# A change to a kernel

A Trainium2 kernel in Tile. Each change is traced through the code before it is run; then its result is given, and at the end why.

## The inputs

From the reference program:

~~~python
D_MODEL = 1024
BATCH = 1
SEQ = 128
DEPTH = 2
DEC_BATCH = 1
DEC_SEQ = 512
PAST_LEN = 128
GRID_W = 64
EPS = 1e-6
MLA_HEADS = 8
MLA_NOPE = 64
MLA_ROPE = 32
MLA_QK = MLA_NOPE + MLA_ROPE
MLA_V = 64
MLA_Q_RANK = 384
MLA_KV_RANK = 256
MLA_WIDTH = MLA_HEADS * MLA_V
ROPE_THETA = 10000.0
ATTN_BLOCK = 128
GDN_HEADS = 4
GDN_DK = 128
GDN_DV = 128
GDN_KW = GDN_HEADS * GDN_DK
GDN_VW = GDN_HEADS * GDN_DV
GDN_CHUNK = 64
CONV_W = 5
CM_GROUPS = 4
CM_CHUNK = 128
CM_WIDTH = 512
CM_GW = CM_WIDTH // CM_GROUPS
N_BRANCH = 3
BRANCH_W = 512
SPLIT_SIZES = (MLA_Q_RANK, MLA_KV_RANK, MLA_ROPE, MLA_WIDTH,
               2 * GDN_KW + GDN_VW, 2 * GDN_HEADS, 2 * GDN_HEADS, GDN_VW,
               CM_WIDTH, CM_WIDTH, CM_WIDTH, N_BRANCH * D_MODEL)
D_IN = sum(SPLIT_SIZES)
kernel_name = "hybrid_mla_gdn_chunkmlp_prefix_diffusion_step"
~~~

The reference program's inputs, by name, type and shape:

~~~text
x_prompt: float32 [1, 128, 1024]
x_sample: float32 [1, 512, 1024]
cache_ckv: float32 [1, 2, 128, 256]
cache_krope: float32 [1, 2, 128, 32]
state_gdn: float32 [1, 2, 2, 4, 128, 128]
c: float32 [1, 1024]
c_ctx: float32 [1024]
norm_g: float32 [2, 1024]
w_mod: float32 [2, 1024, 3072]
b_mod: float32 [2, 3072]
w_in: float32 [2, 1024, 7856]
q_a_norm: float32 [2, 384]
w_uq: float32 [2, 384, 768]
kv_a_norm: float32 [2, 256]
w_ukv: float32 [2, 256, 1024]
q_norm: float32 [2, 96]
k_norm: float32 [2, 96]
conv_w: float32 [2, 5, 1536]
a_log: float32 [2, 2, 4]
dt_bias: float32 [2, 2, 4]
gdn_onorm: float32 [2, 128]
cm_ln_g: float32 [2, 512]
cm_ln_b: float32 [2, 512]
w_s: float32 [2, 4, 128, 128]
b_s: float32 [2, 4, 128]
w_branch: float32 [2, 3, 512, 1024]
w_o: float32 [2, 1024, 1024]
~~~

## The kernel

This version passes the check below. Parts that the changes do not touch are left out, as marked.

~~~python
from contextlib import ExitStack
import concourse.bass as bass
import concourse.tile as tile
from concourse import mybir
from concourse._compat import with_exitstack
F32 = mybir.dt.float32
F32R = mybir.dt.float32r
I32 = mybir.dt.int32
AF = mybir.ActivationFunctionType
ALU = mybir.AluOpType
AX = mybir.AxisListType
PSUM = bass.MemoryType.PSUM
P = 128
NT = 640
NL = 512
HF = 320
KM = 8
DEPTH = 2
NB = {"G": 13, "V": 3, "qkv": 6, "C": 5, "D": 8, "ld": 1, "th": 4, "iv": 7, "Q": 8, "R": 12, "raw": 3, "hi": 3, "lo": 3}
EPS = 1e-6
HP = 100000
QK_SCALE = 96.0 ** -0.5
GELU_C = 0.7978845608028654
GELU_A = 0.044715
B_CQ, B_CKV, B_ZA, B_QKV, B_ZB, B_CU, B_CV, B_ZC, B_GL = 0, 3, 5, 9, 21, 25, 29, 33, 37
BLOCK_COLS = (
# ... lines 27 to 39 left out
def trunk_kernel(ctx: ExitStack, tc: tile.TileContext, a, o, depth=DEPTH, dump=None):
    nc = tc.nc
    V, S, G, PE = nc.vector, nc.scalar, nc.gpsimd, nc.tensor
    const = ctx.enter_context(tc.tile_pool(name="const", bufs=1))
    lay = ctx.enter_context(tc.tile_pool(name="lay", bufs=2))
    sb = ctx.enter_context(tc.tile_pool(name="sb", bufs=2))
    ps = ctx.enter_context(tc.tile_pool(name="ps", bufs=2, space=PSUM))
    uid = [0]
    def T(shape, tag, dt=F32, bufs=None, pool=None):
        uid[0] += 1
        kw = {} if bufs is None else {"bufs": bufs}
        return (pool or sb).tile(shape, dt, tag=tag, name=f"{tag}_{uid[0]}", **kw)
    def pdense():
        return T([P, 512], "dn", pool=ps, bufs=2)
    def pnorm():
        return T([P, 512], "p2", pool=ps, bufs=2)
    def p1():
        return T([P, 512], "mm", pool=ps, bufs=2)
    def p2():
        return T([P, 1024], "p2", pool=ps, bufs=2)
    def X(tag, shape, dt=F32):
        return T(shape, tag, dt, bufs=NB[tag])
    def rsqrt(v, y, w):
        V.tensor_scalar(w.bitcast(I32), v.bitcast(I32), 1, None, ALU.logical_shift_right)
        V.tensor_scalar(y.bitcast(I32), w.bitcast(I32), -1.0, float(0x5F3759DF), ALU.mult, ALU.add)
        for _ in range(3):
            V.tensor_tensor(w, v, y, ALU.mult)
            V.scalar_tensor_tensor(w, w, -0.5, y, ALU.mult, ALU.mult)
            V.scalar_tensor_tensor(y, w, 1.5, y, ALU.add, ALU.mult)
        return y
    def R(shape):
        return X("R", shape)
    def dbg(name, t):
        if dump and name in dump:
            nc.sync.dma_start(dump[name], t)
    def cload(name, shape):
        t = T(shape, "c_" + name, pool=const)
        nc.sync.dma_start(t, a[name])
        return t
    cc = cload("cc", [P, KM, 2])
    sel = cload("sel", [P, 2])
    ident = cload("ident", [P, P])
    dram = ctx.enter_context(tc.tile_pool(name="dram", bufs=1, space=bass.MemoryType.DRAM))
    xt = [None] * KM
    xsrc = [a["xT"][:, k, :] for k in range(KM)]
    masks = T([P, 5, P], "c_masks", pool=const)
    LE, GE, GT, LT, ONE = range(5)
    m01 = T([P, 2], "c_m01", pool=const)
    i16 = T([P, 16], "c_i16", pool=const)
    msk16 = T([P, 2, 32], "c_msk16", pool=const)
    cos = T([P, 6, 32], "c_cos", pool=const)
    sin = T([P, 6, 32], "c_sin", pool=const)
    s32 = T([P, KM, 32], "c_s32", pool=const)
    V.memset(s32, 0.0)
    cth = T([P, KM, 2], "c_cth", pool=const)
    S.activation(cth, cc, AF.Tanh, scale=0.5)
    V.scalar_tensor_tensor(cth, cth, 1.0, cc, ALU.add, ALU.mult)
    V.tensor_scalar(s32[:, :, 0:2], cth, 0.5, None, ALU.mult)
    def wload(src):
        w = X("raw", [P, 512])
        nc.sync.dma_start(w[:, 0 : src.shape[1]], src)
        return w
    def split_w(w, hi, lo):
        S.copy(hi, w)
        V.tensor_tensor(lo, w, hi, ALU.subtract)
    def wsplit(src, m=P):
        n = src.shape[1]
        w, hi, lo = wload(src), X("hi", [P, 512], F32R), X("lo", [P, 512], F32R)
        with tc.high_priority(HP):
            split_w(w[:, 0:n], hi[:, 0:n], lo[:, 0:n])
        return [(hi[:, c : c + m], lo[:, c : c + m]) for c in range(0, n, m)]
    def mm3(out, ah, al, bh, bl, start, stop):
        PE.matmul(out, ah, bh, start=start, stop=False)
        PE.matmul(out, ah, bl, start=False, stop=False)
        PE.matmul(out, al, bh, start=False, stop=stop)
    def dense(wk, xh, xl, evac, m=P):
        for hf in range(2):
            acc = pdense()
            cs = slice(hf * HF, hf * HF + HF)
            for k, (wh, wl) in enumerate(wk):
                mm3(acc[0:m, 0:HF], wh, wl, xh[k][:, cs], xl[k][:, cs], k == 0, k == len(wk) - 1)
            with tc.high_priority(HP):
                evac(acc[0:m, 0:HF], hf * HF, hf * HF + HF)
    class Mod:
        def __init__(self, l):
            self.l = l
            self.bm = T([P, 24], "bmod", pool=lay)
            nc.sync.dma_start(self.bm, a["b_mod"][l])
            self.ng = T([P, KM], "normg", pool=lay)
            nc.sync.dma_start(self.ng, a["norm_g"][l])
            self.raw = T([P, 24, 2], "mod", pool=lay)
            self.sc = T([P, KM, 2], "scale", pool=lay)
            self.gate = T([P, KM, 2], "gate", pool=lay)
        def block(self, j, tag="raw"):
            acc = pdense()
            for hf in range(2):
                w = X(tag, [P, 4, P])
                nc.sync.dma_start(w, a["w_mod"][self.l, j, hf])
                for q in range(4):
                    PE.matmul(acc[32 * q : 32 * q + 32, 0:P], s32[:, 4 * hf + q, :], w[:, q, :], start=(hf == 0), stop=(hf == 1), tile_position=(0, 32 * q))
            rows = X("Q", [P, P])
            S.copy(rows, acc[:, 0:P])
            pm = pdense()
            PE.matmul(pm[:, 0:2], rows, sel, start=True, stop=True)
            m = self.raw[:, j, :]
            S.activation(m, pm[:, 0:2], AF.Identity, bias=self.bm[:, j : j + 1])
            k = j % 8
            if j // 8 == 1:
                V.tensor_scalar(self.sc[:, k, :], m, 1.0, self.ng[:, k : k + 1], ALU.add, ALU.mult)
            if j // 8 == 2:
                V.tensor_scalar(self.gate[:, k, :], m, 0.25, None, ALU.mult)
    STREAMS = ((0, NL, 0), (NL, NT, 1))
    def norm_add(pn, k):
        sq = X("C", [P, NT])
        S.activation(sq, xt[k], AF.Square)
        for t in range(5):
            PE.matmul(pn[:, 8 * t : 8 * t + 1], sq[:, t * P : (t + 1) * P], masks[:, ONE, 0:1], start=(k == 0 and t == 0), stop=(k == KM - 1), skip_group_check=True)
    def make_h(pn, md):
        var, rstd = R([P, 5]), R([P, 5])
        V.tensor_scalar(var, pn[:, 0:40].rearrange("p (a b) -> p a b", b=8)[:, :, 0], 1.0 / 1024, EPS, ALU.mult, ALU.add)
        rsqrt(var, rstd, R([P, 5]))
        prs = p2()
        for t in range(5):
            PE.matmul(prs[:, t * P : (t + 1) * P], rstd[:, t : t + 1].broadcast_to([P, P]), ident, start=True, stop=True)
        hh, hl = [], []
        for k in range(KM):
            n = X("qkv", [P, NT])
            hi = T([P, NT], f"hh{k}", F32R, bufs=1)
            lo = T([P, NT], f"hl{k}", F32R, bufs=1)
            for c0, c1, s in STREAMS:
                V.scalar_tensor_tensor(n[:, c0:c1], xt[k][:, c0:c1], md.sc[:, k, s : s + 1], prs[:, c0:c1], ALU.mult, ALU.mult)
                S.activation(hi[:, c0:c1], n[:, c0:c1], AF.Identity, bias=md.raw[:, k, s : s + 1])
                V.scalar_tensor_tensor(lo[:, c0:c1], n[:, c0:c1], md.raw[:, k, s : s + 1], hi[:, c0:c1], ALU.add, ALU.subtract)
            hh.append(hi)
            hl.append(lo)
        return hh, hl
    def tanh2(psrc, tag="th"):
        t = X("th", [P, HF])
        S.activation(t, psrc, AF.Tanh, scale=0.5)
        return t
    def split2(f):
        hi = X("D", [P, NT], F32R)
        S.copy(hi, f)
        lo = X("D", [P, NT], F32R)
        V.tensor_tensor(lo, f, hi, ALU.subtract)
        return hi, lo
    def spill(t):
        uid[0] += 1
        d_ = dram.tile([P, NT], F32, tag=f"sp{uid[0]}", name=f"sp{uid[0]}")
        nc.sync.dma_start(d_, t)
        return d_
    def layer(l, md, hh, hl, fill):
        K = Kern()
        def lvec(name, shape, src=None):
            t = T(shape, "l_" + name, pool=lay)
            nc.sync.dma_start(t, a[name][l] if src is None else src)
            return t
        def win(b, evac):
            dense(wsplit(a["w_in"][l, b, 0]) + wsplit(a["w_in"][l, b, 1]), hh, hl, evac)
        smallT = X("C", [48, NT])
        dense(wsplit(a["w_small"][l], 48), hh, hl, lambda acc, c0, c1: V.tensor_copy(smallT[:, c0:c1], acc), m=48)
        pt = p1()
        for t in range(5):
            PE.transpose(pt[:, 48 * t : 48 * t + 48], smallT[:, t * P : (t + 1) * P], ident[0:48, 0:48])
        tok = T([P, 5, 48], "tok", bufs=1)
        V.tensor_copy(tok, pt[:, 0:240].rearrange("p (a b) -> p a b", b=48))
        nc.sync.dma_start(o["new_krope"][l], tok[:, 4, 0:32])
        alog = lvec("a_log", [P, 8], a["a_log"][l].partition_broadcast(P))
        dtb = lvec("dt_bias", [P, 8], a["dt_bias"][l].partition_broadcast(P))
        nea = T([P, 8], "nea", bufs=1)
        S.activation(nea, alog, AF.Exp)
        V.tensor_scalar(nea, nea, -1.0, None, ALU.mult)
        bc58 = lambda v: v.unsqueeze(1).broadcast_to([P, 5, 8])
        xa = T([P, 5, 8], "g_xa", bufs=1)
        V.tensor_tensor(xa, tok[:, :, 32:40], bc58(dtb), ALU.add)
        ya = T([P, 5, 8], "g_ya", bufs=1)
        S.activation(ya, xa, AF.Abs)
        S.activation(ya, ya, AF.Exp, scale=-1.0)
        za = T([P, 5, 8], "g_za", bufs=1)
        V.tensor_scalar(za, ya, 2.0, None, ALU.add)
        V.reciprocal(za, za)
        V.tensor_tensor(za, za, ya, ALU.mult)
        z2 = T([P, 5, 8], "g_z2", bufs=1)
        V.tensor_tensor(z2, za, za, ALU.mult)
        acc = T([P, 5, 8], "g_acc", bufs=1)
        V.tensor_scalar(acc, z2, 2.0 / 17, 2.0 / 15, ALU.mult, ALU.add)
        for n in (13, 11, 9, 7, 5, 3, 1):
            V.tensor_tensor(acc, acc, z2, ALU.mult)
            V.tensor_scalar(acc, acc, 2.0 / n, None, ALU.add)
        V.tensor_tensor(acc, acc, za, ALU.mult)
        V.tensor_scalar(xa, xa, 0.0, None, ALU.max)
        V.tensor_tensor(acc, acc, xa, ALU.add)
        g = T([P, 5, 8], "g_g", bufs=1)
        V.tensor_tensor(g, acc, bc58(nea), ALU.mult)
        beta = T([P, 5, 8], "g_beta", bufs=1)
        S.activation(beta, tok[:, :, 40:48], AF.Exp, scale=-1.0)
        V.tensor_scalar(beta, beta, 1.0, None, ALU.add)
        V.reciprocal(beta, beta)
        gflat = g.rearrange("p a b -> p (a b)")
        pg = p1()
        for j, m in enumerate((LE, GE, GT, LT, ONE)):
            PE.matmul(pg[:, 40 * j : 40 * j + 40], masks[:, m, :], gflat, start=True, stop=True)
        E = T([P, 5, 5, 8], "g_E", bufs=1)
        S.activation(E.rearrange("p a b c -> p (a b c)"), pg[:, 0:200], AF.Exp)
        nE = T([P, 2, 5, 8], "g_nE", bufs=1)
        V.tensor_scalar(nE, E[:, 0:2], -1.0, None, ALU.mult)
        dbg(f"E{l}", E)
        dbg(f"beta{l}", beta)
        convw = lvec("conv_w", [P, 12, 5])
        onorm = lvec("gdn_onorm", [P, 1])
        def conv_block(j, outs):
            buf = X("C", [P, NT + 8])
            G.memset(buf[:, 0:2], 0.0)
            G.memset(buf[:, 514:518], 0.0)
            G.memset(buf[:, 646:648], 0.0)
            def evac(acc, c0, c1):
                if c0 == 0:
                    S.copy(buf[:, 2:322], acc)
                else:
                    S.copy(buf[:, 322:514], acc[:, 0:192])
                    S.copy(buf[:, 518:646], acc[:, 192:320])
            win(B_QKV + j, evac)
            cv = X("C", [P, 644])
            S.activation(cv, buf[:, 0:644], AF.Copy, scale=convw[:, j, 0:1])
            for w in range(1, 5):
                V.scalar_tensor_tensor(cv, buf[:, w : w + 644], convw[:, j, w : w + 1], cv, ALU.mult, ALU.add)
            th = X("C", [P, 644])
            S.activation(th, cv, AF.Tanh, scale=0.5)
            V.scalar_tensor_tensor(outs[0], th[:, 0:512], 1.0, cv[:, 0:512], ALU.add, ALU.mult)
            V.scalar_tensor_tensor(outs[1], th[:, 516:644], 1.0, cv[:, 516:644], ALU.add, ALU.mult)
        brB = []
        def qkv_head(h):
            out = []
            for j in (h, 4 + h, 8 + h):
                t = X("qkv", [P, 5, P])
                conv_block(j, (t[:, 0:4, :], t[:, 4, :]))
                out.append(t)
            return out
        def gdn_head(h, qT, kT, vT):
            gx = [X("G", [P, 5, P]), X("G", [P, 5, P])]
            for d in range(2):
                for t in range(5):
# ... lines 282 to 317 left out
            at = [X("G", [P, 5, P]), X("G", [P, 5, P])]
            v5 = lambda p_: p_[:, 0:640].rearrange("p (a b) -> p a b", b=P)
            pgq, pgk = p2(), p2()
            for t in range(5):
# ... lines 322 to 329 left out
            Y = inverse(Bc, br2)
# ... lines 331 to 343 left out
            def vnew(d, t, rp):
                pvn = p1()
                PE.matmul(pvn[:, 0:P], Y[d][:, t, :], rp, start=True, stop=True)
                S.activation(vn[d][:, t, :], pvn[:, 0:P], AF.Copy, scale=br2[:, d, t : t + 1])
                if t != (3, 0)[d]:
                    vs = T([P, P], "Q", bufs=NB["Q"])
                    V.tensor_scalar(vs, pvn[:, 0:P], res[:, d, t : t + 1], None, ALU.mult)
                    return vs
            def att_out(t, acc_z):
                po = p1()
                PE.matmul(po[:, 0:P], at[0][:, t, :], vn[0][:, t, :], start=True, stop=False)
                PE.matmul(po[:, 0:P], at[1][:, t, :], vn[1][:, t, :], start=False, stop=True)
                if acc_z:
                    V.tensor_tensor(z[:, t, :], po[:, 0:P], z[:, t, :], ALU.add)
                else:
                    V.tensor_copy(z[:, t, :], po[:, 0:P])
            for d in range(2):
# ... lines 361 to 367 left out
            for step in range(4):
                for d in range(2):
                    t = step if d == 0 else 3 - step
                    col = 4 * d + h
                    pks = p1()
# ... lines 373 to 376 left out
                    if zdone[t] == 0:
                        S.activation(z[:, t, :], pks[:, P : 2 * P], AF.Copy, scale=E[:, d, t, col : col + 1])
                    else:
                        V.scalar_tensor_tensor(z[:, t, :], pks[:, P : 2 * P], E[:, d, t, col : col + 1], z[:, t, :], ALU.mult, ALU.add)
                    vs = vnew(d, t, rp)
# ... lines 382 to 412 left out
        def inverse(B, br2):
            u4 = lambda t_: t_.rearrange("p (d a) b -> p d a b", d=2)
            Br = X("iv", [P, 5, 32])
            for q in range(4):
# ... lines 417 to 423 left out
            MIR = [16 * (j // 16) + 15 - j % 16 for j in range(32)]
# ... lines 425 to 463 left out
            Y = [X("G", [P, 5, P]), X("G", [P, 5, P])]
            for d in range(2):
                G.memset(Y[d], 0.0)
            YT = X("iv", [P, 5, 64])
            G.memset(YT, 0.0)
            for q in range(4):
                qs = slice(32 * q, 32 * q + 32)
                S.copy(Y[0][qs, :, qs], Y2[qs, 0:5])
                V.tensor_copy(Y[1][qs, :, qs], Y2[qs, 5:10])
                d = 0 if q < 2 else 1
                c = 32 * (q % 2)
                (S.copy if q % 2 else V.tensor_copy)(YT[qs, :, c : c + 32], Y2T[qs, 5 * d : 5 * d + 5, :])
            pc = p2()
            for t in range(5):
# ... lines 478 to 494 left out
            for t in range(5):
                cs = slice(32 * t, 32 * t + 32)
                PE.matmul(pe[32:64, cs], Y2[32:64, t, :], t2[32:64, t, :], start=True, stop=True, tile_position=(32, 32))
                PE.matmul(pe[64:96, cs], Y2[64:96, 5 + t, :], t2[64:96, t, :], start=True, stop=True, tile_position=(64, 64))
            v3 = lambda p_, sl: p_[sl, 0:160].rearrange("p (a b) -> p a b", b=32)
            for b in range(2):
                s0, s1 = slice(64 * b, 64 * b + 32), slice(64 * b + 32, 64 * b + 64)
# ... lines 502 to 515 left out
                cs = slice(64 * t, 64 * t + 64)
                PE.matmul(pg_[lo_, cs], t3[up_, t, :], Y[0][up_, t, up_], start=True, stop=True, tile_position=(64, 0))
                PE.matmul(pg_[up_, cs], t3[lo_, t, :], Y[1][lo_, t, lo_], start=True, stop=True, tile_position=(0, 64))
            V.tensor_scalar(Y[0][lo_, :, up_], pg_[lo_, 0:320].rearrange("p (a b) -> p a b", b=64), -1.0, None, ALU.mult)
            V.tensor_scalar(Y[1][up_, :, lo_], pg_[up_, 0:320].rearrange("p (a b) -> p a b", b=64), -1.0, None, ALU.mult)
            return Y
        def silu_block(b, tag):
            zt = X(tag, [P, NT])
            def evac(acc, c0, c1):
                th = tanh2(acc)
                V.scalar_tensor_tensor(zt[:, c0:c1], th, 1.0, acc, ALU.add, ALU.mult)
            win(b, evac)
            return zt
        def gelu_block(b, tag):
            gt_ = T([P, NT], tag, bufs=1)
            def evac(acc, c0, c1):
                q_ = X("th", [P, HF])
                S.activation(q_, acc, AF.Square)
                V.scalar_tensor_tensor(q_, q_, 1.0 / GELU_A, acc, ALU.add, ALU.mult)
                S.activation(q_, q_, AF.Tanh, scale=GELU_C * GELU_A)
                V.scalar_tensor_tensor(gt_[:, c0:c1], q_, 1.0, acc, ALU.add, ALU.mult)
            win(b, evac)
            return gt_
        wsT = X("C", [P, 4, P])
        nc.sync.dma_start(wsT, a["w_sT"][l])
        bsb = X("C", [P, 512])
        nc.sync.dma_start(bsb, a["b_s"][l].partition_broadcast(P))
        lng = lvec("cm_ln_g", [P, 4])
        lnb = lvec("cm_ln_b", [P, 4])
        prs = pdense()
        PE.matmul(prs, masks[:, ONE, :], wsT.rearrange("p a b -> p (a b)"), start=True, stop=True)
        b2 = X("C", [P, 4, P])
        for q in range(4):
            V.scalar_tensor_tensor(b2[:, q, :], prs[:, q * P : (q + 1) * P], lnb[:, q : q + 1], bsb[:, q * P : (q + 1) * P], ALU.mult, ALU.add)
        lngh = T([P, 4], "lngh", bufs=1)
        V.tensor_scalar(b2, b2, 0.5, None, ALU.mult)
        V.tensor_scalar(lngh, lng, 0.5, None, ALU.mult)
        heads = [qkv_head(0), qkv_head(1)]
        gd = [gdn_head(0, *heads[0])]
        next(gd[0])
        gd.append(gdn_head(1, *heads[1]))
        next(gd[1])
        next(gd[0])
        next(gd[0], None)
        gv = [gelu_block(B_CV + q, f"ya{q}") for q in range(4)]
        heads.append(qkv_head(2))
        gd.append(gdn_head(2, *heads[2]))
        next(gd[2])
        next(gd[1])
        next(gd[1], None)
        vnt = []
        mv = T([P, 5, 2], "mv", bufs=1)
        for t in range(5):
            pt = pdense()
            for q in range(4):
                PE.transpose(pt[:, q * P : (q + 1) * P], gv[q][:, t * P : (t + 1) * P], ident)
            st6 = T([P, 6], "st6", bufs=2)
            V.bn_stats(st6, pt)
            V.bn_aggr(mv[:, t, :], st6)
            vx = X("D", [P, 512])
            S.copy(vx, pt)
            vnt.append(vx)
        lv = R([P, 5])
        V.tensor_scalar(lv, mv[:, :, 1], 4.0 * EPS, None, ALU.add)
        lrs = rsqrt(lv, R([P, 5]), R([P, 5]))
        for t in range(5):
            V.tensor_scalar(vnt[t], vnt[t], mv[:, t, 0:1], lrs[:, t : t + 1], ALU.subtract, ALU.mult)
        cu = [gelu_block(B_CU + q, f"ya{4 + q}") for q in range(4)]
        heads.append(qkv_head(3))
        gd.append(gdn_head(3, *heads[3]))
        next(gd[3])
        next(gd[2])
        next(gd[2], None)
        brC = []
        for q in range(4):
            zc = silu_block(B_ZC + q, "D")
            V.tensor_tensor(cu[q], cu[q], zc, ALU.mult)
            for t0, t1 in ((0, 4), (4, 5)):
                n, cs = t1 - t0, slice(t0 * P, t1 * P)
                psv = pdense()
                for t in range(t0, t1):
                    PE.matmul(psv[:, (t - t0) * P : (t - t0 + 1) * P], vnt[t][:, q * P : (q + 1) * P], wsT[:, q, :], start=True, stop=True)
                sv = X("ld", [P, 4, P])
                V.scalar_tensor_tensor(sv[:, 0:n, :], psv[:, 0 : n * P].rearrange("p (a b) -> p a b", b=P), lngh[:, q : q + 1],
                                       b2[:, q, :].unsqueeze(1).broadcast_to([P, n, P]), ALU.mult, ALU.add)
                V.tensor_tensor(cu[q][:, cs], cu[q][:, cs], sv[:, 0:n, :].rearrange("p a b -> p (a b)"), ALU.mult)
            brC.append(cu[q])
        next(gd[3])
        next(gd[3], None)
        yacc = []
        def branch(n, brs):
            bh, bl = [], []
            for q, f in enumerate(brs):
                if n < 2:
                    u = X("ld", [P, NT])
                    nc.sync.dma_start(u, f)
                    f = silu_block((B_ZA, B_ZB)[n] + q, "C")
                    V.tensor_tensor(f, f, u, ALU.mult)
                hi, lo = split2(f)
                bh.append(hi)
                bl.append(lo)
            for m in range(KM):
                ga = {}
                def ev1(acc, c0, c1):
                    ga[c0] = X("th", [P, HF])
                    S.activation(ga[c0], acc, AF.Tanh, scale=0.5)
                if fill:
                    fill.pop(0)()
                win(B_GL + 8 * n + m, ev1)
                first = len(yacc) <= m
                if first:
                    yacc.append(T([P, NT], f"ya{m}", bufs=1))
                y = yacc[m]
                def ev2(acc, c0, c1):
                    if first:
                        V.scalar_tensor_tensor(y[:, c0:c1], ga[c0], 1.0, acc, ALU.add, ALU.mult)
                    else:
                        V.scalar_tensor_tensor(ga[c0], ga[c0], 1.0, acc, ALU.add, ALU.mult)
                        V.tensor_tensor(y[:, c0:c1], y[:, c0:c1], ga[c0], ALU.add)
                dense(wsplit(a["w_branch"][l, n, m]), bh, bl, ev2)
        qa = lvec("q_a_norm", [P, 3])
        kva = lvec("kv_a_norm", [P, 2])
        qkn = lvec("qk_n", [64, 2])
        qv = T([96, 1], "qv", bufs=1)
        V.memset(qv[64:96, :], 1.0)
        V.tensor_tensor(qv[0:64, :], qkn[:, 0:1], qkn[:, 1:2], ALU.mult)
        qn32 = lvec("qn_rope", [P, 32], a["qn_rope"][l].partition_broadcast(P))
        kn32 = lvec("kn_rope", [P, 32], a["kn_rope"][l].partition_broadcast(P))
        tabs = []
        for w32 in (qn32, kn32):
            ct = T([P, 6, 32], "rt_c", bufs=2)
            V.tensor_tensor(ct, cos, w32.unsqueeze(1).broadcast_to([P, 6, 32]), ALU.mult)
            sw = T([P, 2, 2, 8], "rt_w", bufs=2)
            w4 = w32.rearrange("p (a b c) -> p a b c", a=2, b=2)
            V.tensor_copy(sw[:, :, 0, :], w4[:, :, 1, :])
            V.tensor_copy(sw[:, :, 1, :], w4[:, :, 0, :])
            stt = T([P, 6, 32], "rt_s", bufs=2)
            V.tensor_tensor(stt, sin, sw.rearrange("p a b c -> p (a b c)").unsqueeze(1).broadcast_to([P, 6, 32]), ALU.mult)
            tabs.append((ct, stt))
        ones1 = masks[:, ONE, 0:1]
        def lowrank(b0, n, norm, tag):
            his, los, sqs = [], [], []
            for j in range(n):
                hi = X("qkv" if n == 3 else "C", [P, NT], F32R)
                lo = X("qkv" if n == 3 else "C", [P, NT], F32R)
                sq = X("G", [P, NT])
                his.append(hi)
                los.append(lo)
                sqs.append(sq)
                def evac(acc, c0, c1):
                    S.activation(hi[:, c0:c1], acc, AF.Copy, scale=norm[:, j : j + 1])
                    V.scalar_tensor_tensor(lo[:, c0:c1], acc, norm[:, j : j + 1], hi[:, c0:c1], ALU.mult, ALU.subtract)
                    S.activation(sq[:, c0:c1], acc, AF.Square)
                    if tag == "ckv" and c0:
                        S.copy(ckvc[:, j, :], acc[:, 192:320])
                win(b0 + j, evac)
            pss = p1()
            for t in range(5):
                for j in range(n):
                    PE.matmul(pss[:, t : t + 1], sqs[j][:, t * P : (t + 1) * P], ones1, start=(j == 0), stop=(j == n - 1))
            return his, los, pss
        ckvc = T([P, 2, P], "iv", bufs=NB["iv"])
        cqh, cql, pss = lowrank(B_CQ, 3, qa, "cq")
        rqv = R([P, 5])
        V.tensor_scalar(rqv, pss[:, 0:5], 1.0 / 384, EPS, ALU.mult, ALU.add)
        rq = rsqrt(rqv, T([P, 5], "rq", bufs=1), R([P, 5]))
        rq2 = T([P, 5], "rq2", bufs=1)
        V.tensor_tensor(rq2, rq, rq, ALU.mult)
        V.tensor_scalar(rq2, rq2, 1.0 / 96, None, ALU.mult)
        ckh, ckl, pss = lowrank(B_CKV, 2, kva, "ckv")
        rkv = T([P, 6], "rkv", bufs=1)
        V.memset(rkv[:, 5:6], 1.0)
        rkvv = R([P, 5])
        V.tensor_scalar(rkvv, pss[:, 0:5], 1.0 / 256, EPS, ALU.mult, ALU.add)
        rsqrt(rkvv, rkv[:, 0:5], R([P, 5]))
        rkv2 = T([P, 6], "rkv2", bufs=1)
        V.tensor_tensor(rkv2, rkv, rkv, ALU.mult)
        V.tensor_scalar(rkv2, rkv2, 1.0 / 96, None, ALU.mult)
        pt = p1()
        cks = T([P, 2, P], "iv", bufs=NB["iv"])
        for j in range(2):
            V.tensor_scalar(cks[:, j, :], ckvc[:, j, :], kva[:, j : j + 1], None, ALU.mult)
            PE.transpose(pt[:, j * P : (j + 1) * P], cks[:, j, :], ident)
        nck = T([P, 256], "iv", bufs=NB["iv"])
        V.tensor_scalar(nck, pt[:, 0:256], rkv[:, 4:5], None, ALU.mult)
        nc.sync.dma_start(o["new_ckv"][l], nck)
        cch = T([P, 2, P], "iv", bufs=NB["iv"])
        nc.sync.dma_start(cch, a["cache_ckvT"][l])
        cchh = T([P, 2, P], "iv", F32R, bufs=NB["iv"])
        cchl = T([P, 2, P], "iv", F32R, bufs=NB["iv"])
        for j in range(2):
            S.copy(cchh[:, j, :], cch[:, j, :])
            V.tensor_tensor(cchl[:, j, :], cch[:, j, :], cchh[:, j, :], ALU.subtract)
        krt = T([P, 6, 32], "krt", bufs=1)
        V.tensor_copy(krt[:, 0:5, :], tok[:, :, 0:32])
        nc.sync.dma_start(krt[:, 5, :], a["cache_krope"][l])
        ksq = T([P, 6, 32], "ksq", bufs=1)
        V.tensor_tensor(ksq, krt, krt, ALU.mult)
# ... lines 714 to 725 left out
        def awsplit(src, n):
            w, hi, lo = X("G", [P, 576]), X("G", [P, 576], F32R), X("G", [P, 576], F32R)
            nc.sync.dma_start(w[:, 0:n], src)
            split_w(w[:, 0:n], hi[:, 0:n], lo[:, 0:n])
            return hi, lo
        def attn_pair(hp):
# ... lines 732 to 747 left out
            for j in range(2):
                sq = X("G", [P, 5, 96])
                S.activation(sq, qn[j], AF.Square)
                V.tensor_reduce(ss[:, j, :], sq, AX.X, ALU.add)
            bc25 = lambda v: v.unsqueeze(1).broadcast_to([P, 2, 5])
            V.tensor_tensor(ss, ss, bc25(rq2), ALU.mult)
            V.tensor_scalar(ss, ss, EPS, None, ALU.add)
# ... lines 755 to 772 left out
            for t in range(6):
                cs = slice(t * P, (t + 1) * P)
                pk = p1()
                for j in range(2):
                    js = slice(j * 256, (j + 1) * 256)
                    xh, xl = (ckh[j][:, cs], ckl[j][:, cs]) if t < 5 else (cchh[:, j, :], cchl[:, j, :])
                    mm3(pk[:, 0:256], xh, xl, wkh[:, js], wkl[:, js], j == 0, j == 1)
                p3 = pk[:, 0:256].rearrange("p (h c) -> p h c", h=2)
                for j in range(2):
                    S.copy(kn[j][:, t, 0:64], p3[:, j, 0:64])
                S.activation(Vt[:, t, :, :] if t < 5 else Vc, p3[:, :, 64:128], AF.Copy, scale=rkv[:, t : t + 1])
            ss = R([P, 2, 6])
            for j in range(2):
                sq = X("G", [P, 6, 64])
                S.activation(sq, kn[j][:, :, 0:64], AF.Square)
                V.tensor_reduce(ss[:, j, :], sq, AX.X, ALU.add)
            bc26 = lambda v: v.unsqueeze(1).broadcast_to([P, 2, 6])
            V.tensor_tensor(ss, ss, bc26(rkv2), ALU.mult)
            V.tensor_tensor(ss, ss, bc26(ssr), ALU.add)
# ... lines 792 to 804 left out
                dbg(f"kT{l}", kT[0])
            psc = p1()
            for j in range(2):
                PE.matmul(psc[:, j * P : (j + 1) * P], qT[j][:, 512:640], kT[j][:, 512:640], start=True, stop=True)
            mx = T([P, 2], "mx", bufs=2)
            V.tensor_reduce(mx, psc[:, 0:256].rearrange("p (h c) -> p h c", h=2), AX.X, ALU.max)
            V.tensor_scalar(mx, mx, -QK_SCALE, None, ALU.mult)
            pc = T([P, 2, P], "iv", bufs=NB["iv"])
            lc = T([P, 2], "lsum", bufs=2)
            for j in range(2):
                S.activation(pc[:, j, :], psc[:, j * P : (j + 1) * P], AF.Exp, scale=QK_SCALE, bias=mx[:, j : j + 1], accum_out=lc[:, j : j + 1])
            V.reciprocal(lc, lc)
            V.tensor_tensor(pc, pc, lc.unsqueeze(2).broadcast_to([P, 2, P]), ALU.mult)
            ptc = p1()
            for j in range(2):
                PE.transpose(ptc[:, j * P : (j + 1) * P], pc[:, j, :], ident)
            pcT = T([P, 2, P], "iv", bufs=NB["iv"])
            S.copy(pcT, ptc[:, 0:256].rearrange("p (h c) -> p h c", h=2))
            oa = X("G", [P, NT])
            for qt in range(4):
                qs = slice(qt * P, (qt + 1) * P)
                PT = []
                for j in range(2):
                    psS = p2()
                    PE.matmul(psS[:, 0:512], qT[j][:, qs], kT[j][:, 0:512], start=True, stop=True)
                    PE.matmul(psS[:, 512:640], qT[j][:, qs], kTc[:, j, :], start=True, stop=True)
                    mx = T([P, 1], "mx1", bufs=3)
                    V.tensor_reduce(mx, psS[:, 0:640], AX.X, ALU.max)
                    V.tensor_scalar(mx, mx, -QK_SCALE, None, ALU.mult)
                    pp = X("G", [P, NT])
                    ls = T([P, 1], "ls1", bufs=3)
                    S.activation(pp, psS[:, 0:640], AF.Exp, scale=QK_SCALE, bias=mx[:, 0:1], accum_out=ls[:, 0:1])
                    V.reciprocal(ls, ls)
                    V.tensor_scalar(pp, pp, ls[:, 0:1], None, ALU.mult)
                    pst = p2()
                    for kt in range(5):
                        PE.transpose(pst[:, kt * P : (kt + 1) * P], pp[:, kt * P : (kt + 1) * P], ident)
                    pT = X("G", [P, 5, P])
                    S.copy(pT.rearrange("p a b -> p (a b)"), pst[:, 0:640])
                    PT.append(pT)
                po = p1()
                for kt in range(5):
                    for e in range(2):
                        es = slice(64 * e, 64 * e + 64)
                        PE.matmul(po[es, 0:P], Vt[:, kt, e, :] if kt < 4 else Vc[:, e, :], PT[e][:, kt, :],
                                  start=(kt == 0), stop=(kt == 4), tile_position=(0, 64 * e))
                S.copy(oa[:, qs], po[:, 0:P])
            po = p1()
            for e in range(2):
                es = slice(64 * e, 64 * e + 64)
                PE.matmul(po[es, 0:128], Vt[:, 4, e, :], pcT[:, e, :], start=True, stop=True, tile_position=(0, 64 * e))
            S.copy(oa[:, 512:640], po[:, 0:128])
            brA.append(spill(oa))
        for hp in range(4):
            attn_pair(hp)
        branch(2, brC)
        branch(1, brB)
        branch(0, brA)
        yh, yl = [], []
        for k in range(KM):
            hi_ = T([P, NT], f"hh{k}", F32R, bufs=1)
            S.copy(hi_, yacc[k])
            lo_ = T([P, NT], f"hl{k}", F32R, bufs=1)
            V.tensor_tensor(lo_, yacc[k], hi_, ALU.subtract)
            yh.append(hi_)
            yl.append(lo_)
        last = l == depth - 1
        pn = None if last else pnorm()
        for m in range(KM):
            wk = wsplit(a["w_o"][l, m, 0]) + wsplit(a["w_o"][l, m, 1])
            xo = X("ld", [P, NT])
            nc.sync.dma_start(xo, xsrc[m])
            xn = T([P, NT], f"ya{m}", bufs=1)
            def evac(acc, c0, c1):
                cuts = ((0, c1, 0),) if c0 == 0 else ((c0, NL, 0), (NL, c1, 1))
                for b0, b1, s in cuts:
                    V.scalar_tensor_tensor(xn[:, b0:b1], acc[:, b0 - c0 : b1 - c0], md.gate[:, m, s : s + 1], xo[:, b0:b1], ALU.mult, ALU.add)
            dense(wk, yh, yl, evac)
            if last:
                nc.sync.dma_start(o["y"][:, m, :], xn)
            else:
                xt[m] = xn
                xsrc[m] = spill(xn)
                norm_add(pn, m)
        return pn
    for k in range(KM):
        xt[k] = T([P, NT], f"ya{k}", bufs=1)
        nc.sync.dma_start(xt[k], a["xT"][:, k, :])
    for name, t in (("masks", masks), ("m01", m01), ("i16", i16), ("msk16", msk16), ("cos", cos), ("sin", sin)):
        nc.sync.dma_start(t, a[name])
    mods = [Mod(l) for l in range(depth)]
    pn = pnorm()
    for k in range(KM):
        norm_add(pn, k)
    for k in range(KM):
        mods[0].block(k, "G")
        mods[0].block(8 + k, "G")
    for l in range(depth):
        hh, hl = make_h(pn, mods[l])
        fill = [] if l else [lambda j=j: mods[0].block(j) for j in range(16, 24)]
        if l + 1 < depth:
            nxt = [lambda j=j: mods[l + 1].block(j) for j in range(24)]
            fill = [(lambda f=nxt[3 * i : 3 * i + 3], g=g: [u() for u in [g] + f]) for i, g in enumerate(fill)]
        pn = layer(l, mods[l], hh, hl, fill)
def shape_constants(np):
    p = np.arange(128)
    f = lambda x: np.ascontiguousarray(x, dtype=np.float32)
    le = p[:, None] <= p[None, :]
    masks = np.stack([le, le.T, ~le, ~le.T, np.ones((128, 128), bool)], 1)
    masks[:, 2] = p[:, None] > p[None, :]
    masks[:, 3] = p[:, None] < p[None, :]
    low = (p % 32) < 16
    m01 = np.stack([low, ~low], 1)
    i16 = (p[:, None] % 16) == np.arange(16)[None, :]
    c32 = np.arange(32)
    msk16 = np.stack([low[:, None] & (c32 >= 16)[None, :], (~low)[:, None] & (c32 < 16)[None, :]], 1)
    sel = (p[:, None] % 32) == np.arange(2)[None, :]
    inv = np.float32(10000.0) ** (-np.arange(8, dtype=np.float32) / np.float32(8))
    tok = np.arange(512)
    ang = np.stack([(tok // 64).astype(np.float32)[:, None] * inv, (tok % 64).astype(np.float32)[:, None] * inv], 1)
    cs, sn = np.cos(ang), np.sin(ang)
    cos = np.stack([cs, cs], 2).reshape(4, 128, 32)
    sin = np.stack([-sn, sn], 2).reshape(4, 128, 32)
    cos = np.concatenate([cos, np.ones((2, 128, 32))], 0).transpose(1, 0, 2)
    sin = np.concatenate([sin, np.zeros((2, 128, 32))], 0).transpose(1, 0, 2)
    return {"ident": f(np.eye(128)), "masks": f(masks), "m01": f(m01), "i16": f(i16), "msk16": f(msk16),
            "sel": f(sel), "cos": f(cos), "sin": f(sin)}
def lay_out(np, x):
    f = np.ascontiguousarray
    L = DEPTH
    A = {k: np.asarray(v) for k, v in x.items()}
    d = shape_constants(np)
    toks = np.concatenate([A["x_sample"][0], A["x_prompt"][0]], 0)
    d["xT"] = f(toks.T.reshape(8, 128, 640).transpose(1, 0, 2))
    d["cc"] = f(np.stack([A["c"][0], A["c_ctx"]], 1).reshape(8, 128, 2).transpose(1, 0, 2))
    d["w_mod"] = f(A["w_mod"].reshape(L, 2, 4, 128, 24, 128).transpose(0, 4, 1, 3, 2, 5))
    d["b_mod"] = f(A["b_mod"].reshape(L, 24, 128).transpose(0, 2, 1))
    d["norm_g"] = f(A["norm_g"].reshape(L, 8, 128).transpose(0, 2, 1))
    w = A["w_in"]
    cols = np.concatenate([np.arange(s, s + 128) for s in BLOCK_COLS])
    d["w_in"] = f(w[:, :, cols].reshape(L, 2, 4, 128, len(BLOCK_COLS), 128).transpose(0, 4, 1, 3, 2, 5)).reshape(L, len(BLOCK_COLS), 2, 128, 512)
    small = np.concatenate([w[:, :, 640:672], w[:, :, 2720:2736]], 2)
    d["w_small"] = f(small.reshape(L, 8, 128, 48).transpose(0, 2, 1, 3)).reshape(L, 128, 384)
    d["w_uq"] = f(A["w_uq"].reshape(L, 3, 128, 4, 192).transpose(0, 3, 2, 1, 4)).reshape(L, 4, 128, 576)
    d["w_ukv"] = f(A["w_ukv"].reshape(L, 2, 128, 4, 256).transpose(0, 3, 2, 1, 4)).reshape(L, 4, 128, 512)
    d["w_branch"] = f(A["w_branch"].reshape(L, 3, 4, 128, 8, 128).transpose(0, 1, 4, 3, 2, 5)).reshape(L, 3, 8, 128, 512)
    d["w_o"] = f(A["w_o"].reshape(L, 2, 4, 128, 8, 128).transpose(0, 4, 1, 3, 2, 5)).reshape(L, 8, 2, 128, 512)
    d["q_a_norm"] = f(A["q_a_norm"].reshape(L, 3, 128).transpose(0, 2, 1))
    d["kv_a_norm"] = f(A["kv_a_norm"].reshape(L, 2, 128).transpose(0, 2, 1))
    d["qk_n"] = f(np.stack([A["q_norm"][:, 0:64], A["k_norm"][:, 0:64]], 2))
    d["qn_rope"] = f(A["q_norm"][:, 64:96])
    d["kn_rope"] = f(A["k_norm"][:, 64:96])
    d["conv_w"] = f(A["conv_w"].reshape(L, 5, 12, 128).transpose(0, 3, 2, 1))
    d["a_log"] = f(A["a_log"].reshape(L, 8))
    d["dt_bias"] = f(A["dt_bias"].reshape(L, 8))
    d["gdn_onorm"] = f(A["gdn_onorm"].reshape(L, 128, 1))
    d["cm_ln_g"] = f(A["cm_ln_g"].reshape(L, 4, 128).transpose(0, 2, 1))
    d["cm_ln_b"] = f(A["cm_ln_b"].reshape(L, 4, 128).transpose(0, 2, 1))
    d["w_sT"] = f(A["w_s"].transpose(0, 3, 1, 2))
    d["b_s"] = f(A["b_s"].reshape(L, 512))
    d["cache_ckvT"] = f(A["cache_ckv"][0].reshape(L, 128, 2, 128).transpose(0, 3, 2, 1))
    d["cache_krope"] = f(A["cache_krope"][0])
    d["state"] = f(A["state_gdn"][0])
    return d
OUTS = {"y": (128, 8, 640), "new_ckv": (2, 128, 256), "new_krope": (2, 128, 32), "new_state": (2, 2, 4, 128, 128)}
def kernel(**inputs):
    import numpy as np
    import concourse.bacc as bacc
    from concourse.bass_utils import run_bass_kernel_spmd
    arrays = lay_out(np, inputs)
    nc = bacc.Bacc("TRN2", target_bir_lowering=False, num_devices=1)
    a = {k: nc.dram_tensor(f"in_{k}", v.shape, mybir.dt.from_np(v.dtype), kind="ExternalInput").ap() for k, v in arrays.items()}
    o = {k: nc.dram_tensor(f"out_{k}", s, F32, kind="ExternalOutput").ap() for k, s in OUTS.items()}
    with tile.TileContext(nc) as tc:
        trunk_kernel(tc, a, o)
    r = run_bass_kernel_spmd(nc, [{f"in_{k}": v for k, v in arrays.items()}], core_ids=[0]).results[0]
    y = r["out_y"].transpose(2, 1, 0).reshape(640, 1024)
    return (
        np.ascontiguousarray(y[512:])[None],
        np.ascontiguousarray(y[:512])[None],
        np.asarray(r["out_new_ckv"])[None],
        np.asarray(r["out_new_krope"])[None],
        np.asarray(r["out_new_state"])[None],
    )
~~~

## The check

Each version is built for the chip and then run in the instruction-level simulator with its race detector on. The run must end, and the outputs must be finite and agree with the reference within bounds. A version can fail by a data race, a semaphore race, a deadlock, NaN or inf, wrong values, a read of memory that it has not written, or a refusal by the build. The simulator fills memory that was never written with NaN and refuses most reads of bytes that still belong to an earlier tile. Tile gives a tile its slot at its first write; tiles of one tag take their slots in the order in which the code first writes them, while other ready work may be reordered; a deadlock over slots is found when the kernel is built. The race detector takes semaphore waits and drains, with what follows from them, as order. Queue order serves between TensorE's matmuls and transposes, except in the row-tile case below; on another engine it does not order a compute instruction's write after an earlier compute instruction's read, whatever the distance. It also counts as data races, when nothing orders them, two engines on one PSUM bank and 32-partition quadrant, reads included; two matmuls from different row tiles of one tiling mode into one bank and quadrant; and two Pool instructions in which different Q7 cores both read or both write the same 16 partitions, the cores being counted from each operand's start partition. A wait on an engine's compute instruction covers its earlier compute instructions. Most reads of SBUF or PSUM bytes last written under another tensor's name are refused, padding included.

## Change 1, to the kernel above

~~~diff
--- before.py
+++ after.py
@@ -137,7 +137,7 @@
                 nc.sync.dma_start(w, a["w_mod"][self.l, j, hf])
                 for q in range(4):
                     PE.matmul(acc[32 * q : 32 * q + 32, 0:P], s32[:, 4 * hf + q, :], w[:, q, :], start=(hf == 0), stop=(hf == 1), tile_position=(0, 32 * q))
-            rows = X("Q", [P, P])
+            rows = T([P, P], "mrow", bufs=1)
             S.copy(rows, acc[:, 0:P])
             pm = pdense()
             PE.matmul(pm[:, 0:2], rows, sel, start=True, stop=True)
@@ -188,6 +188,7 @@
         d_ = dram.tile([P, NT], F32, tag=f"sp{uid[0]}", name=f"sp{uid[0]}")
         nc.sync.dma_start(d_, t)
         return d_
+    mods = []
     def layer(l, md, hh, hl, fill):
         K = Kern()
         def lvec(name, shape, src=None):
@@ -603,6 +604,7 @@
         next(gd[3])
         next(gd[3], None)
         yacc = []
+        left = [24]
         def branch(n, brs):
             bh, bl = [], []
             for q, f in enumerate(brs):
@@ -619,8 +621,10 @@
                 def ev1(acc, c0, c1):
                     ga[c0] = X("th", [P, HF])
                     S.activation(ga[c0], acc, AF.Tanh, scale=0.5)
-                if fill:
-                    fill.pop(0)()
+                left[0] -= 1
+                while len(fill) > left[0]:
+                    u, j = fill.pop(0)
+                    mods[u].block(j)
                 win(B_GL + 8 * n + m, ev1)
                 first = len(yacc) <= m
                 if first:
@@ -892,7 +896,7 @@
         nc.sync.dma_start(xt[k], a["xT"][:, k, :])
     for name, t in (("masks", masks), ("m01", m01), ("i16", i16), ("msk16", msk16), ("cos", cos), ("sin", sin)):
         nc.sync.dma_start(t, a[name])
-    mods = [Mod(l) for l in range(depth)]
+    mods.extend(Mod(l) for l in range(depth))
     pn = pnorm()
     for k in range(KM):
         norm_add(pn, k)
@@ -901,10 +905,9 @@
         mods[0].block(8 + k, "G")
     for l in range(depth):
         hh, hl = make_h(pn, mods[l])
-        fill = [] if l else [lambda j=j: mods[0].block(j) for j in range(16, 24)]
+        fill = [] if l else [(0, j) for j in range(16, 24)]
         if l + 1 < depth:
-            nxt = [lambda j=j: mods[l + 1].block(j) for j in range(24)]
-            fill = [(lambda f=nxt[3 * i : 3 * i + 3], g=g: [u() for u in [g] + f]) for i, g in enumerate(fill)]
+            fill += [(l + 1, j) for j in range(24)]
         pn = layer(l, mods[l], hh, hl, fill)
 def shape_constants(np):
     p = np.arange(128)
~~~

### Trace

1. The hunks, in order.
 - Hunk 1: in `Mod.block`, `rows` moves from tag "Q" (8 slots) to a new tag "mrow" in pool `sb`, `bufs=1`, [128,128] F32, 512 B per partition.
 - Hunk 2: an empty list `mods` is made before `layer` is defined.
 - Hunk 3: `left = [24]` is made once per layer.
 - Hunk 4: `branch` lowers `left[0]` and pops `(u, j)` pairs while `len(fill) > left[0]`, then calls `mods[u].block(j)`. This touches tags "raw", "mrow" and "dn", plus the `raw`, `sc` and `gate` tiles of each Mod.
 - Hunk 5: `mods.extend(...)` replaces the assignment.
 - Hunk 6: `fill` becomes a flat list of pairs instead of grouped lambdas.

2. Names. `layer` closes over `mods`, which is bound before the definition and extended in place. No later line rebinds it, so the closure and `mods[l]` in the last loop see the same two objects. Does `u` in the while loop damage the tile `u = X("ld", [P, NT])`? That tile is used only in the earlier `for q, f` loop, by the DMA and by `V.tensor_tensor(f, f, u, ALU.mult)`, both traced before the `m` loop starts. `j` is local to `branch`, and neither `ev1` nor `ev2` captures `u` or `j`.

3. The counts for layer 0. `fill` holds (0,16)..(0,23) and then (1,0)..(1,23), which is 32 pairs. `branch` is called with n = 2, 1, 0, each with 8 trips of `m`.
 - First trip (n=2, m=0): left = 23 and 32 > 23, so nine pairs go: (0,16)..(0,23) and (1,0).
 - Second trip: left = 22, 23 remain, and one pair goes, (1,1).
 - Middle trip (n=1, m=4, the 13th): left = 11, 12 remain, and (1,12) goes.
 - Last trip (n=0, m=7): left = 0, one remains, and (1,23) goes.
 The total is 9 + 23 = 32, so no block is lost and none is run twice. The loop cannot pop from an empty list, because `left[0]` never goes below 0.

4. The counts for layer 1. `fill = []` since l is 1, and `l + 1 < depth` is 2 < 2, false. `left` starts at 24 again and falls to 0, and 0 > left[0] never holds. The blocks of Mod 1 were all run in layer 0.

5. Is each modulation value written before it is read? `md.gate[:, m, s : s + 1]` of layer 0 is read in the `w_o` loop, after all three branches. Blocks 16..23 of Mod 0 write it at the first trip of branch 2. `make_h(pn, mods[1])` reads `md.sc[:, k]` and `md.raw[:, k]`. Raw columns 0..7 come from blocks 0..7 and `sc` from blocks 8..15, the latter ending at the 16th trip. The gates of layer 1 come from blocks 16..23, ending at the 24th. All these writes stand before the reads in the code, so they are tracked as dependencies on the same named tiles. Blocks 0..15 of Mod 0 still run before `make_h` in the outer code.

6. Slots of pool `lay`. "mod", "scale" and "gate" have two slots, and exactly two Mods allocate them. Mod 1's tiles get first writes later than before, but no third tile of those tags exists, so a late first write takes the free slot.

7. Can one slot of "mrow" deadlock? Per block, `S.copy(rows, acc[:, 0:P])` writes it and `PE.matmul(pm[:, 0:2], rows, sel, ...)` is its only reader. Block n+1's copy waits for block n's matmul. That matmul needs its own copy and a "dn" slot for `pm`. With two "dn" slots, `acc` takes one and `pm` can take the other. Where two blocks run back to back, block n+1's `acc` can take the slot freed by block n's copy, and block n+1's `pm` the one freed when block n's pm readers finish. Nothing in block n waits for block n+1, so no cycle forms. The cost is only less overlap.

8. Does a block now fall inside a live group on "dn" or "raw"? It is called before `win(B_GL + 8 * n + m, ev1)`. By then the previous `dense(wsplit(a["w_branch"]...), bh, bl, ev2)` has had all its matmuls and evacuations traced. No "dn", "raw", "hi", "lo" or "th" tile is needed by an instruction later than the block. `bh` and `bl` stay in "D", up to 8 slots, which the block does not use. A block needs two "raw" tiles in turn, out of three slots. During branches 1 and 0 the same holds on every trip, and the "ld" slot is only used before the `m` loop. `pn = pnorm()` comes after the branches, so it does not meet the moved blocks either.

9. PSUM within a block. The four matmuls of each `hf` write partitions 32q..32q+31 at `tile_position=(0, 32 * q)`. They use all 128 rows and one column tile each, hence four different quadrants of one bank and a single row tile. The PSUM page of the Trainium skill states that a start flag clears bits per bank and written quadrant, so q = 1 does not spoil the group of q = 0. `pm` is another "dn" tile, and its matmul reads `rows`, so it comes only after ScalarE's copy has read `acc`. ScalarE reads `acc` only after the matmuls, by the tracked dependency, and the block body has no other change.

10. Operands of the new tile. `rows` is F32 in SBUF, written by ScalarE from PSUM as before, all 128×128 of it, and read whole by TensorE. Shape and dtype equal the old one. No byte goes unwritten, since the four quadrants of `acc[:, 0:P]` are all written first.

11. Removing the "Q" allocations. `vs` in `vnew` still uses "Q". Fewer tiles contend for it, and no wait that orders another buffer depended on them, as each slot reuse carries its own release. "Q" keeps its 8 slots, so the new tag adds 512 B.

12. Space, in bytes per partition, from printed tags.
 - G 13×2560 = 33280; qkv 15360; C 5×2592 = 12960; D 20480; ld 2560; th 5120; raw, hi and lo 9×2048 = 18432.
 - iv at 1280 is 8960; Q at 512 is 4096; R about 768; V at an assumed 2560 is 7680.
 - hh and hl 40960; ya 20480; const about 6144; `lay` about 2432; small `sb` tiles about 8736.
 The sum is 208448, and with "mrow" 208960. The SBUF page of the Trainium skill gives about 208 KiB usable. That leaves about 3,900 B for tags in the left-out lines. Those lines are missing, so the total cannot be closed. Growth is 512 B, and no printed line shows an overflow.

13. Weighing. The arithmetic of every block is unchanged, and so are the accumulation groups. The riskiest new access is the late write of `mods[1].raw` and `sc` against `make_h` of layer 1. The countdown `left[0]` reaching 0 at the last trip closes it. The one-slot "mrow" closes by its single reader. What remains is the thin SBUF margin, where a refusal for lack of space would be the first fault met. The forecast is a pass, with space as the residual doubt.

Verdict before the run: it passes the check (chance of passing: 85 in 100).

### Result

The version passed the check.

## Why change 1 passed

A near version read memory that it had not written, or went out of bounds:

~~~text
RuntimeError: Attempt to read data for sbuf tensor gate_29_122 (id: 34) accessed memory that's uninitialized
~~~

From that version to this one:

~~~diff
--- before.py
+++ after.py
@@ -605,4 +605,5 @@
         next(gd[3], None)
         yacc = []
+        left = [24]
         def branch(n, brs):
             bh, bl = [], []
@@ -621,8 +622,8 @@
                     ga[c0] = X("th", [P, HF])
                     S.activation(ga[c0], acc, AF.Tanh, scale=0.5)
-                for _ in range(2 if len(fill) > 24 else 1):
-                    if fill:
-                        u, j = fill.pop(0)
-                        mods[u].block(j)
+                left[0] -= 1
+                while len(fill) > left[0]:
+                    u, j = fill.pop(0)
+                    mods[u].block(j)
                 win(B_GL + 8 * n + m, ev1)
                 first = len(yacc) <= m
~~~

The place most easily broken is the schedule of the Mod blocks. Layer 0 starts with 32 pairs in `fill` but has only 24 trips of `for m in range(KM)` over three branches. `left[0] -= 1` with `while len(fill) > left[0]` pops 9 pairs on the first trip and one on each of the other 23. That makes 32, with (1,23) on the last trip.

The near version popped two pairs only while `len(fill) > 24`. The length went 32, 30, 28, 26, 24 over four trips, and the 20 trips left removed 20 more. Pairs (1,20)..(1,23) were never run, and layer 1 starts with an empty `fill`. Those blocks write `self.gate[:, k, :]` for k = 4..7.

The message names `gate_29_122`. Counting calls of `T`, 3 loads, 8 further constants, 8 `xt` tiles and 5 per Mod make number 29 the gate of Mod 1. The read is likely `md.gate[:, m, s : s + 1]` in the `w_o` loop at m = 4, since the message names the tensor and not the instruction.

The deciding rule, that most reads of SBUF bytes that were never written are refused, comes from the check and the message. The counts come from the code.

On a chip. No chip run of this version is shown, and a pass in the simulator leaves that open.

The trace in hindsight. The forecast was right. Step 3 decided it, by the count 9 + 23 = 32, and step 5 tied blocks 16..23 to the gates. Step 13 is false where it names "the late write of `mods[1].raw` and `sc`" as what the countdown "reaching 0 at the last trip" closes. The parts that `make_h` reads, raw columns 0..7 and `sc`, are complete at the 16th trip, as step 5 says; the last trip serves gate column 7, and the near version failed on the gate. Step 12 rests on a guess ("V at an assumed 2560") and on left-out lines; its printed products and the sum 208448 recount correctly. The pass settles the space doubt and the build-time slot doubt on "mrow".

To carry over. When deferred work is spread over a fixed number of loop trips, count the items consumed over all trips against the items queued, and check that the last items are written before their reader, here the gate columns of the next layer.
